# A change to a kernel

A Trainium2 kernel in raw Bass. Each change is traced through the code before it is run; then its result is given, and at the end why.

## The inputs

From the reference program:

~~~python
D_MODEL = 1024
BATCH = 1
SEQ = 512
DEPTH = 1
N_META = 16
BLOCK = 128
META_PAD = BLOCK - N_META
HEAD_DIM = 64
SB_HEADS = (D_MODEL // 2) // HEAD_DIM
RWKV_HEADS = (D_MODEL // 2) // HEAD_DIM
SB_WIDTH = SB_HEADS * HEAD_DIM
RWKV_WIDTH = RWKV_HEADS * HEAD_DIM
MIX_WIDTH = SB_WIDTH + RWKV_WIDTH
D_FF = 2816
W_LORA = 32
A_LORA = 32
G_LORA = 96
N_RWKV_COLS = 3 * RWKV_WIDTH + W_LORA + A_LORA + G_LORA
IN_COLS = 3 * SB_WIDTH + N_RWKV_COLS
RMS_EPS = 1e-6
LNX_EPS = 64e-5
GRID_W = 64
A_HEADS = 4
B_HEADS = 8
NA_ROWS_MAX = 8
NA_COLS = 16
C_HEADS = 8
C_KV_HEADS = 2
WINDOW = 128
T5_BUCKETS = 32
T5_MAX_DIST = 128
N_BRANCH = 3
BRANCH_W = 512
A_COLS = 3 * A_HEADS * 2 * HEAD_DIM
B_COLS = 3 * B_HEADS * HEAD_DIM
C_COLS = (C_HEADS + 2 * C_KV_HEADS) * HEAD_DIM
IN_COLS_2 = A_COLS + B_COLS + C_COLS
EPS = 1e-6
NEG = -1e30
_drawn_inputs = setup_inputs
def setup_inputs(seed=0):
    out = dict(first_inputs(seed))
    for name, value in second_inputs(seed + 1).items():
        if name != "x":
            out[name + "_2"] = value
    return out
def setup_inputs(seed=0):
    import zlib
    import numpy as np
    out = dict(_drawn_inputs(seed))
    spreads = {}
    factors = {'ffn1_norm': 4.651,
     'mix_norm': 2.909,
     'rwkv_w_up': 3.522,
     'rwkv_k_k': 20.167,
     'rwkv_k_a': 2.77,
     'rwkv_lnx_w': 21.291,
     'rwkv_lnx_b': 21.362,
     'ffn2_norm': 6.824,
     'lambda_q2_2': 4.614,
     'lambda_k2_2': 175.288,
     'subln_gain_2': 2.885,
     'sink_logits_2': 66.333,
     'norm_ffn2_2': 3.049}
    for name, (base, spread) in spreads.items():
        noise = np.random.default_rng([zlib.crc32(name.encode()), seed]).standard_normal(out[name].shape)
        drawn = base * np.exp(spread * noise) if base else spread * noise
        out[name] = __import__('jax').numpy.asarray(drawn.astype(out[name].dtype))
    for name, factor in factors.items():
        out[name] = (out[name] * factor).astype(out[name].dtype)
    return out
~~~

## The kernel

This version passes the check below. Parts that the changes do not touch are left out, as marked.

~~~python
import itertools
import math
from contextlib import ExitStack
import numpy as np
import concourse.bass as bass
from concourse import mybir
F32 = mybir.dt.float32
F32R = mybir.dt.float32r
ALU = mybir.AluOpType
ACT = mybir.ActivationFunctionType
AX = mybir.AxisListType
D = 1024
DT = D // 128
NM, SEQ = 16, 512
# ... lines 15 to 17 left out
FT = DFF // 128
# ... lines 19 to 23 left out
CH = 64
# ... lines 25 to 131 left out
class Weights:
    def __init__(self, dram):
# ... lines 134 to 143 left out
        self.done, ring, steps = {}, [], 0
        for stage in stages:
            if stage[0] == "ffn":
                f = stage[1]
                ring += ffn_ring(f)
                for kind, x, y in STEPS_OF_FFN:
                    if kind == "p" or kind == "down":
                        steps += 1
                        self.done[kind, f, x, y] = steps
            else:
                ring += [[unit] for unit in stage]
                for unit in stage:
                    steps += 1
                    self.done[unit] = steps
        self.items, self.at, self.half, self.freed = [], {}, [], []
        pairs, last = [], 0
        for held in ring:
            for x, item in enumerate(held):
# ... lines 162 to 164 left out
                if item[0] == "f":
                    self.half.append((NSPLIT, None))
                    value, last = last, self.done["p", item[1], item[2], 4]
# ... lines 168 to 176 left out
    def ends_of(self, held):
        step = {"c": 5, "d": 6, "e": 7, "g": 3}
        if len(held) == 2:
            return [self.done["p", f, n, step[kind]] for kind, f, n in held]
        if held[0][0] == "ab":
            _, f, n = held[0]
            return [self.done["p", f, n, 1], self.done["p", f, n, 2]]
        return [self.done[held[0]]] * 2
    def order_loads(self, dram):
# ... lines 186 to 195 left out
        for i, item in enumerate(self.items):
# ... lines 197 to 199 left out
            if kind == "ab":
# ... lines 201 to 203 left out
                if n == 0:
                    for x in range(NR, NR + NX):
                        free[x] = (self.done["p", f, 0, 5], ("t3_lo", t3_made(f, 3)), ("t4f", 4 * f + 4))
                a = min((0, 2, 4) if n > 1 else (0, 2), key=lambda x: max(free[x][0], free[x + 1][0]))
                ended = self.done["p", f, max(n - 1, 0), 6]
# ... lines 209 to 220 left out
SEMAPHORES = (
# ... lines 222 to 224 left out
    + ["w_hi", "w_lo", "w_used",
# ... lines 226 to 236 left out
GOES_ON = {"m1": ("lora", 8), "m2": ("knorm", 5), "gated": ("rkb", 4), "a_z": ("sb_z", 24),
# ... lines 238 to 240 left out
           "yh": ("kroot", 1), "over": ("kn", 1), "srec": ("lw", 0), "nt1": ("ran", 4), "nt2": ("am", 4),
           "fin": ("kp", 4), "a_sum": ("sb_scan", 8), "vr_sum": ("sb_diff", 8),
           "a_y": ("rk", 4), "a_den": ("chi", 4), "a_inv": ("rho", 4), "a_scl": ("bonus", 4),
           "a_nl": ("guard", 1), "vr_inv": ("rec", 1), "yl": ("ends", 4),
# ... lines 245 to 250 left out
        self.engine, self.sems, self.passed = engine, sems, {}
    def wait_ge(self, name, value):
        if value > self.passed.get(name, 0):
            self.passed[name] = value
            self.engine.wait_ge(self.sems[name], value + GOES_ON.get(name, ("", 0))[1])
def taken_in_turn(takes, slots):
    at = {}
    for i, (name, _) in enumerate(takes):
        at[name] = (i % slots, takes[i - slots][1] if i >= slots else ("load", 0))
    return at
def pairs_in_turn(takes, released, first=0):
    at = {}
    for i, (name, end) in enumerate(takes):
        pair = (first + i) % 4
        at[name] = (pair, (released[2 * pair], released[2 * pair + 1]))
        released[2 * pair] = released[2 * pair + 1] = end
    return at
ROOTS = [2, 4, 5, 8, 7, 10, 11, 12]
FFN = [(FULL, "ffn1_gate", "ffn1_up", "ffn1_down", 0, 0), (REAL, "ffn2_gate", "ffn2_up", "ffn2_down", 2, 2),
       (FULL, "ffn1_gate_2", "ffn1_up_2", "ffn1_down_2", 3, 4),
       (REAL, "ffn2_gate_2", "ffn2_up_2", "ffn2_down_2", 6, 6)]
ROWS_OF_GRID = "all tokens, halves of whole rows"
DOWN_PAIRS = [[3, 1, 2, 0, 1, 2, 3, 0], [3, 1, 0, 2, 3, 0, 1, 2], [3, 1, 2, 3, 0, 1, 2, 3], [3, 1, 0, 2, 3, 0, 1, 2]]
GATE_ORDER = [2, 3, 4, 5, 0, 1, 6, 7]
def mixer_units():
    units = [("a", h, i) for h in range(4) for i in range(4)]
    for p, i in itertools.product(range(4), range(4)):
        units += [("b", p, i), ("c", p, i)]
    return units
STEPS = {"PE": [(3, "turn"), (4, "values"), (0, "scores")],
         "ACT": [(3, "pt"), (1, "exp"), (5, "square"), (5, "yh")],
         "DVE": [(5, "out"), (1, "soft"), (2, "join"), (5, "yl")]}
def mixer_order(units, engine):
    return [(units[r - late], step) for r in range(len(units) + 5) for late, step in STEPS[engine]
            if 0 <= r - late < len(units)]
def mixer_counts(units):
    count, made = {}, {}
    def event(name, *keys):
        made[name] = made.get(name, 0) + 1
        for key in keys:
            count[name, key] = made[name]
    for u, step in mixer_order(units, "PE"):
        kind, h, i = u
        heads = kind in ("a", "b", "c")
        if step == "scores" and kind == "a":
            event("a_z", (u, 0))
        if step == "scores" and heads:
            event("a_z", (u, 1))
        if step == "turn":
            event("a_turn", u)
        if step == "values" and heads:
            event("a_val", u)
    for u, step in mixer_order(units, "ACT"):
        kind, h, i = u
        heads = kind in ("a", "b", "c")
        if step == "pt" and heads:
            event("a_pt")
            event("a_pt", u)
        if step == "exp" and heads:
            event("a_exp", (u, 0))
            event("a_exp", (u, 1))
            if kind == "c":
# ... lines 313 to 320 stand in the diff
            event("a_y", u)
        if step == "soft" and kind in ("a", "b", "c"):
            if kind in ("a", "c"):
                event("a_min", (u, 0))
                event("a_min", (u, 1))
            event("a_sum", (u, 0))
            event("a_sum", (u, 1))
            if kind == "c":
                event("a_sink", u)
        if step == "join" and kind in ("a", "b", "c"):
            if kind == "c":
                event("a_den", u)
            event("a_inv", u)
            if kind == "a":
                event("a_nl", u)
# ... lines 336 to 343 stand in the diff
    with ctx:
        S = {name: ctx.enter_context(nc.semaphore("s_" + name)) for name in SEMAPHORES}
        S.update({name: S[old] for name, (old, _) in GOES_ON.items()})
        base = -(-nc.sbuf_base // 32) * 32
        total_cols = (nc.sbuf_usable_end - base) // 4
        names = set()
        def place(name, at, *shape, dtype=F32):
            n = -(-int(np.prod(shape)) // 8) * 8
            assert at % 8 == 0 and at + n <= total_cols, (name, at, n, total_cols)
            while name in names:
                name += "_"
            names.add(name)
            t = nc.alloc_sbuf_tensor_at(name, [128, *shape], dtype, offset=base + 4 * at)
            return t[tuple(slice(None) for _ in range(len(shape) + 1))], at + n
        X, at = place("X", 0, DT, L)
        WR, at = place("WR", at, NR, SLOT)
        WH, at = place("WH", at, NSPLIT, SLOT, dtype=F32R)
        WL, at = place("WL", at, NSPLIT, SLOT, dtype=F32R)
        CST, at = place("CST", at, NCONST)
        VEC, at = place("VEC", at, NVEC)
# ... lines 364 to 372 left out
        FREE = at
# ... lines 374 to 398 left out
        PS = ctx.enter_context(nc.psum_tensor("PS", [128, 8, 512], F32))
# ... lines 400 to 438 left out
        def chunk_home(s, at, small):
# ... lines 440 to 443 left out
            if small is None:
# ... lines 445 to 469 left out
        VC, AFTER_V = place("VC", at, 5, 128)
# ... lines 471 to 474 left out
        YL, at = place("YL", AFTER_V, 8, SEQ, dtype=F32R)
# ... lines 476 to 485 left out
        YH, at = place("YH", FREE, 12, SEQ, dtype=F32R)
        MH, at = place("MH", at, DT, SEQ, dtype=F32R)
        ML_FIRST, _ = place("ML_FIRST", at, 2, SEQ, dtype=F32R)
        YL_C, at = place("YL_C", FREE + 22 * L, 4, SEQ, dtype=F32R)
# ... lines 490 to 502 left out
        def pcols(pair, R, lo=0, hi=128):
            return PS[lo:hi, 2 * pair:2 * pair + 2, 0:HALF] if R is FULL else PS[lo:hi, 2 * pair, 0:SEQ]
        def tcols(t, R):
            return t.rearrange("p (a b) -> p a b", a=2) if R is FULL else t[:, NM:L]
# ... lines 507 to 510 left out
        def spans(pair, R):
            if R is FULL:
                return [(PS[:, 2 * pair + a, 0:HALF], a * HALF, (a + 1) * HALF) for a in range(2)]
            if R is ROWS_OF_GRID:
# ... lines 515 to 517 left out
        U, DONE = W.at, W.done
# ... lines 519 to 645 left out
        count = mixer_counts(units)
        heads_of = [u for u in units if u[0] in ("a", "b", "c")]
        place_of = {u: k for k, u in enumerate(heads_of)}
        def ahead(u, n):
            k = place_of[u] - n
            return heads_of[k] if k >= 0 else None
# ... lines 652 to 655 left out
        def split_unit(i):
# ... lines 657 to 659 left out
            cols = slice(0, SLOT) if half is None else slice(512 * half, 512 * half + 512)
# ... lines 661 to 669 left out
        def pe_product(e, q, pair_name, parts, halves, R, done, ready=None, order=None):
# ... lines 671 to 673 left out
            for name, n in parts:
# ... lines 675 to 677 left out
                for k in order or range(n):
# ... lines 679 to 682 left out
                    for left, right in ((wh, hi), (wh, lo), (wl, hi)):
                        for bank, a, b in spans(pair, R):
                            last = e.matmul(bank, left[:, cols], right[:, a:b] if right.shape[1] == L else right,
                                            start=(kt == 0 and left is wh and right is hi),
                                            stop=(kt == total - 1 and left is wl))
                    kt += 1
                last.then_inc(S[done], 1)
        def norm_halves(k):
            return NHI[:, k, :], NLO[:, k, :]
        def tiles_in(R):
            return [(i, a, n) for i, (a, n) in enumerate(TOK) if R is FULL or i > 0]
# ... lines 694 to 717 left out
        def act_spread(e, q, s, R):
# ... lines 719 to 721 left out
            if R is FULL:
# ... lines 723 to 740 left out
        def act_split(e, q, i):
            if i < len(W.items):
                src = split_source(q, i)
                w = src.shape[1]
                q.wait_ge("w_used", W.freed[i])
                e.activation(split_unit(i)[0][:, 0:w], src, ACT.Copy).then_inc(S["w_hi"], 1)
        def dve_split(e, q, i):
            if i < len(W.items):
# ... lines 749 to 756 left out
                e.tensor_tensor(lo[:, 0:w], src, hi[:, 0:w].bitcast(F32), ALU.subtract).then_inc(S["w_lo"], 1)
# ... lines 758 to 762 left out
        def dve_sum(e, q, f, n, which):
# ... lines 764 to 767 left out
            before = (f, n - 1) if n else (f - 1, FT - 1)
            if b and which == 1:
                q.wait_ge("w_lo", U[("c", *before)] + 1)
                q.wait_ge("w_lo", U[("e", *before)] + 1)
            if b and which == 2:
                q.wait_ge("w_lo", U[("d", *before)] + 1)
            if b and which == 3:
                q.wait_ge("w_lo", U[("g", *before)] + 1)
# ... lines 776 to 804 left out
        def dve_gained(e, q, ng, gain, k, R):
            hi, lo, x = (tcols(t[:, k, :], R) for t in (NHI, NLO, X))
            q.wait_ge("n_hi", DT * ng + k + 1 - (2 if ng > 5 else 0))
            e.scalar_tensor_tensor(out=lo, in0=x, scalar=vec(gain, k), in1=hi.bitcast(F32), op0=ALU.mult,
                                   op1=ALU.subtract).then_inc(S["n_lo"], 1)
        GAINS, W_EPS, RCOL_1 = FOLD[:, 0:8], FOLD[:, 8:13], FOLD[:, 16:20]
        def wide(R):
            return HALF if R is FULL else SEQ // 2
        def half_of(t, R, x):
            a = HALF * x if R is FULL else NM + SEQ // 2 * x
            return t[:, a:a + wide(R)]
        def both_halves(t, R):
            return tcols(t, FULL) if R is FULL else t[:, NM:L].rearrange("p (a b) -> p a b", a=2)
# ... lines 818 to 823 left out
        def act_operands(e, q, f, k, square):
            R, g = FFN[f][0], gain_of(f, k)
            w, a, i = wide(R), NM if f == 2 else 0, k % 4
            if k < 4:
# ... lines 828 to 830 left out
                square()
# ... lines 832 to 839 left out
            square()
# ... lines 841 to 857 left out
        def dve_operands(e, q, f, k):
# ... lines 859 to 864 left out
            if k < 4:
                e.scalar_tensor_tensor(out=OPL[:, 0, k, a:w], in0=x0[:, a:w], scalar=g, in1=OPH[:, 0, k, a:w].bitcast(F32),
                                       op0=ALU.mult, op1=ALU.subtract).then_inc(S["n_lo"], 1)
                q.wait_ge("g12", 4 * f + k + 1)
                if f == 2:
                    e.tensor_tensor(T14[:, k, 0:a], META[:, 0, k, :], G12[:, k % 2, 0:a], ALU.subtract)
                e.scalar_tensor_tensor(out=T14[:, k, a:w], in0=x0[:, a:w], scalar=g, in1=G12[:, k % 2, a:w],
                                       op0=ALU.mult, op1=ALU.subtract).then_inc(S["t1f"], 1)
# ... lines 873 to 875 left out
            if f == 2:
                e.scalar_tensor_tensor(out=OPL[:, 1, i, a:w], in0=x0[:, a:w], scalar=g, in1=OPH[:, 1, i, a:w].bitcast(F32),
                                       op0=ALU.mult, op1=ALU.subtract)
                e.scalar_tensor_tensor(out=OPL[:, 2, i, 0:w], in0=x1, scalar=g, in1=OPH[:, 2, i, 0:w].bitcast(F32),
                                       op0=ALU.mult, op1=ALU.subtract).then_inc(S["n_lo"], 1)
            else:
                e.scalar_tensor_tensor(out=OPL[:, 1:3, i, 0:w], in0=both_halves(X[:, k, :], R), scalar=g,
                                       in1=OPH[:, 1:3, i, 0:w].bitcast(F32), op0=ALU.mult, op1=ALU.subtract).then_inc(S["n_lo"], 1)
# ... lines 884 to 887 left out
            e.scalar_tensor_tensor(out=T2F[:, i, 0:w], in0=x1, scalar=NEGS[:, f, k:k + 1], in1=T14[:, i, 0:w], op0=ALU.mult,
                                   op1=ALU.subtract).then_inc(S["t2f"], 1)
# ... lines 890 to 893 left out
            e.tensor_tensor(OPL[:, 4, i, 0:w], T2F[:, i, 0:w], OPH[:, 4, i, 0:w].bitcast(F32),
                            ALU.subtract).then_inc(S["t_lo"], 1)
# ... lines 896 to 899 left out
        def dve_first_low(e, q, f, k):
# ... lines 901 to 903 left out
            e.tensor_tensor(OPL[:, 3, k, 0:w], T14[:, k, 0:w], OPH[:, 3, k, 0:w].bitcast(F32),
                            ALU.subtract).then_inc(S["t_lo"], 1)
        def dve_third(e, q, f, i):
# ... lines 907 to 911 left out
            for sem, dst, row in (("t3f", T3F, i), ("t4f", T14, k)):
                if f == 2:
                    e.scalar_tensor_tensor(out=dst[:, i, 0:a], in0=META[:, 0, row, :], scalar=-1.0, in1=T2F[:, i, 0:a],
                                           op0=ALU.mult, op1=ALU.subtract)
                e.scalar_tensor_tensor(out=dst[:, i, a:w], in0=half_of(X[:, row, :], R, 0)[:, a:w], scalar=NEGS[:, f, row:row + 1],
                                       in1=T2F[:, i, a:w], op0=ALU.mult, op1=ALU.subtract).then_inc(S[sem], 1)
        def dve_third_low(e, q, f, i):
            w = wide(FFN[f][0])
            q.wait_ge("t3_hi", t3_made(f, i))
            e.tensor_tensor(OPL[:, 5, i, 0:w], T3F[:, i, 0:w], OPH[:, 5, i, 0:w].bitcast(F32),
                            ALU.subtract).then_inc(S["t3_lo"], 1)
        def dve_late_operands(e, q, f, part):
# ... lines 924 to 932 left out
            elif part == 1:
                q.wait_ge("t3_hi", 1)
                e.tensor_tensor(OPL[:, 5, :, 0:w], T3F[:, :, 0:w], OPH[:, 5, :, 0:w].bitcast(F32),
                                ALU.subtract).then_inc(S["t3_lo"], 1)
            if part == 2:
                q.wait_ge("t4_hi", f + 1)
                e.tensor_tensor(T4L[:, :, 0:w], T14[:, :, 0:w], T4H[:, :, 0:w].bitcast(F32), ALU.subtract).then_inc(S["t4_lo"], 1)
# ... lines 940 to 956 left out
        def dve_to_meta(e, q, m):
# ... lines 958 to 963 left out
            if m == 1:
                q.wait_ge("meta_hi", 2)
                for x in range(2):
                    e.tensor_tensor(OPL[:, x, :, 0:NM], META[:, 0, 4 * x:4 * x + 4], OPH[:, x, :, 0:NM].bitcast(F32),
                                    ALU.subtract).then_inc(S["meta_lo"], 1)
# ... lines 969 to 971 left out
        def pool_to_meta(e, q):
            for k in ADDED_BY_POOL[2]:
                for s, dst in ((3, ACC), (4, ACC_2)):
                    done = acc_after(s, k)
                    slot, _ = tmp_of["sq", s, k]
                    q.wait_ge("sq", 24 + 2 * k + s - 2)
                    q.wait_ge("acc", done - 2 if k > 1 else 0)
                    e.tensor_tensor(dst[:, NM:L], dst[:, NM:L], TMP[:, slot, NM:L], ALU.add).then_inc(S["acc"], 1)
        def pe_square_sums(e, q, f, src, k, opens=False):
# ... lines 981 to 984 left out
            for t in ((4, 3) if f == 2 else (s,)):
                R = FFN[f][0] if f != 2 or src is None and t == 4 else REAL
                at = PS[:, 2 * pair + 1, HALF:HALF + 5] if t != 3 else PS[:, 2 * pair + 1, HALF + 7:HALF + 12]
                if src is None:
# ... lines 989 to 998 left out
                elif src is not None:
# ... lines 1000 to 1067 left out
        def pe_step(e, q, f, n, s):
# ... lines 1069 to 1102 left out
            last.then_inc(S["w_used"], 1)
        def h_pair(R, j):
            at = 2 * j % HS
            hi, lo = (HH_A, HL_A) if at < HS // 2 else (HH_B, HL_B)
            cols = slice(0, L) if R is FULL else slice(NM, L)
# ... lines 1108 to 1111 left out
        def tmp_pair(R, j):
            return TMP[:, 2 * j % 4:2 * j % 4 + 2, (0 if R is FULL else NM):L]
        def du_tile(n, x):
            return TMPU[:, x, :] if n % 2 else TMP[:, (n + x) % 4, :]
        def pe_down(e, q, f, c, m, kind):
# ... lines 1117 to 1125 left out
            for t in range(FT - 2 if early and kind == "down" else first, FT - 2 if kind == "part" else end):
# ... lines 1127 to 1129 left out
                for left, right in ((wh, hi), (wh, lo), (wl, hi)):
                    for bank, a, b in spans(pair, R):
                        last = e.matmul(bank, left[:, cols], right[:, a:b], start=t == first and left is wh and right is hi,
                                        stop=t == end - 1 and left is wl, skip_group_check=True)
            if kind == "down":
                last.then_inc(S["w_used"], 1)
# ... lines 1136 to 1153 left out
        def act_hidden(e, q, f, n):
# ... lines 1155 to 1159 left out
            else:
                if 2 * j >= HS:
                    q.wait_ge("w_used", DONE["down", f, 0 if 2 * j - HS < CHUNKS[0][1] else 1, DT - 1])
                e.activation(h_pair(R, j)[0], tmp_pair(R, j), ACT.Copy).then_inc(S["h_hi"], 1)
        def act_ffn(e, q, f, after):
# ... lines 1165 to 1167 left out
            for step in STEPS_OF_FFN:
                kind, x, y = step
                b = FT * f + x
                if kind == "p" and y == 1:
# ... lines 1172 to 1177 left out
                    q.wait_ge("w_used", DONE["p", f, x, 1])
                    e.activation(half_of(du_tile(x, 0), R, 0), PS[:, du_bank(x, 1), 0:w], ACT.Copy).then_inc(S["r1"], 1)
                if kind == "p" and y == 5:
                    if x % 2 == 0:
                        q.wait_ge(*tmp_of["h", f, x + 1][1])
                    q.wait_ge("w_used", DONE["p", f, x, 5])
                    e.activation(half_of(du_tile(x, 1), R, 1), PS[:, du_bank(x, 5), 0:w], ACT.Copy).then_inc(S["r5"], 1)
                if kind == "p" and y == 6:
                    q.wait_ge("w_used", DONE["p", f, x, 6])
# ... lines 1187 to 1211 left out
        def dve_low_hidden(e, q, f, n):
# ... lines 1213 to 1215 left out
            e.tensor_tensor(lo, tmp_pair(R, j), hi.bitcast(F32), ALU.subtract).then_inc(S["h_lo"], 1)
# ... lines 1217 to 1227 left out
        def dve_second_tile(e, q, f, n):
# ... lines 1229 to 1231 left out
            q.wait_ge("w_used", DONE["p", f, n, 4])
# ... lines 1233 to 1239 left out
        def dve_down(e, q, f, c, m):
            R, s = FFN[f][0], FFN[f][5]
            done, t = 24 * f + 8 * c + m + 1, down_tile(c, m)
            q.wait_ge("w_used", DONE["down", f, c, m])
# ... lines 1244 to 1250 left out
            q.wait_ge("d_t", done)
            e.scalar_tensor_tensor(out=tcols(X[:, m, :], R), in0=tcols(t, R), scalar=0.5, in1=tcols(X[:, m, :], R),
                                   op0=ALU.mult, op1=ALU.add).then_inc(S["added"], 1)
        def dve_ffn(e, q, f, after):
# ... lines 1255 to 1258 left out
            for step in STEPS_OF_FFN:
# ... lines 1260 to 1268 left out
                if kind == "p" and y == 2:
                    t = half_of(du_tile(x, 0), R, 0)
                    q.wait_ge("r1", b + 1)
                    q.wait_ge("w_used", DONE["p", f, x, 2])
# ... lines 1273 to 1275 left out
                if kind == "p" and y == 7:
# ... lines 1277 to 1283 left out
                    q.wait_ge("w_used", DONE["p", f, x, 7])
# ... lines 1285 to 1287 left out
                if kind == "p" and y == 3:
                    t = half_of(du_tile(x, 0), R, 1)
                    q.wait_ge("r2", b + 1)
                    q.wait_ge("w_used", DONE["p", f, x, 3])
# ... lines 1292 to 1329 left out
        def pe_end_sums(e, q, x):
            for src in (ACC, LAST_SQUARES):
                for t in range(2):
                    a = NM + 256 * x + 128 * t
                    last = e.matmul(end_sums(x)[:, t:t + 1], src[:, a:a + 128], cst("ones", 128, 1),
                                    start=src is ACC and t == 0, stop=src is not ACC, skip_group_check=True)
# ... lines 1336 to 1392 left out
        def pe_values(e, q, name, cols):
# ... lines 1394 to 1397 left out
            for u in range(DT // per):
# ... lines 1399 to 1409 left out
                last.then_inc(S["w_used"], 1)
        def act_values(e, q, name, cols, dst, s, done, between=None):
# ... lines 1412 to 1416 left out
            q.wait_ge("w_used", DONE[name, units - 1])
            q.wait_ge("rt", ROOTS[s])
            for t, (a, n) in enumerate(TOK):
                pair, _ = pair_of[name, t // 2]
                e.activation(dst[0:n, t, :], PS[0:n, 2 * pair + t % 2, 0:cols], ACT.Copy,
                             scale=RCOL[0:n, t:t + 1]).then_inc(S[done], 1)
        def dve_head(e, q, name, sem, i, dst, by, s):
            q.wait_ge("w_used", DONE[name])
# ... lines 1425 to 1427 left out
        def dve_grid_head(e, q, name, i, at, by):
            pair, _ = pair_of["head", "qk2", i]
            q.wait_ge("w_used", DONE[name])
# ... lines 1431 to 1437 left out
        def pe_project_1(e, q):
            for j, name in enumerate(SHIFTED):
                pe_product(e, q, ("shift", j), [(name, DT)], norm_halves, FULL, "w_used",
# ... lines 1441 to 1454 left out
            for i, name in enumerate(heads_1):
                pe_product(e, q, ("head", "qk", i), [(name, DT)], norm_halves, FULL, "w_used")
# ... lines 1457 to 1564 left out
        def dve_shift(e, q, j, unit):
# ... lines 1566 to 1571 left out
            q.wait_ge("w_used", DONE[unit])
# ... lines 1573 to 1581 left out
            e.tensor_tensor(TMP[0:rows, slot, :], RAW[0:rows, r, 0:L], RAW[0:rows, r, 1:L + 1],
                            ALU.subtract).then_inc(S["sh_diff"], 1)
# ... lines 1584 to 1629 left out
        def act_exponents(e, q, c):
            inverse, decay, rate = WORK[c % 2]
            q.wait_ge("ran", c + 1)
            e.activation(inverse, decay, ACT.Exp, scale=math.exp(-0.5)).then_inc(S["dinv"], 1)
            q.wait_ge("dinv", c + 1)
            e.activation(decay, decay, ACT.Exp, scale=-math.exp(-0.5)).then_inc(S["dec"], 1)
# ... lines 1636 to 1671 left out
        def dve_kappa(e, q, c):
# ... lines 1673 to 1676 left out
            before = decay[:, NM:L].rearrange("p (a n) -> p a n", n=CH)[:, :, 0:CH - 1]
            e.tensor_tensor(chunks, chunks, before, ALU.mult).then_inc(S["kappa"], 1)
        def pool_prepare(e, q):
            q.wait_ge("w_used", DONE["in_wag", 0])
# ... lines 1681 to 1694 left out
        for kind, p in ("z", 0), ("z", 1), ("t", 0), ("z", 2), ("v", 0), ("t", 1), ("z", 3), ("v", 1), ("t", 2), ("v", 2), ("t", 3), ("v", 3):
# ... lines 1696 to 1698 left out
        def pe_breaking(e, q):
            q.wait_ge("v_out", 5)
            for kind, p, x, y in sb_order:
# ... lines 1702 to 1717 left out
                if kind == "t":
# ... lines 1719 to 1721 left out
                    for k, (i, j) in enumerate(sb_groups[y]):
                        first, w = (sb_at[i], NM) if j is None else (sb_at[i] + NM + 128 * j, 128)
# ... lines 1724 to 1761 left out
        def dve_breaking(e, q):
# ... lines 1763 to 1768 left out
            for h in range(NH):
# ... lines 1770 to 1777 left out
                e.tensor_tensor(KEEPS[:, h % 4, 0:1343], PROD[:, 1:1344], PROD[:, 0:1343],
                                ALU.subtract).then_inc(S["sb_diff"], 1)
# ... lines 1780 to 1962 left out
        def four(bank, w=64):
# ... lines 1964 to 2045 left out
                    e.tensor_tensor(STT, four(chunk_bank["update", c][0]), ST[:, c % 2], ALU.add).then_inc(S["grown"], 1)
# ... lines 2047 to 2123 left out
        def dve_head_norm(e, q):
# ... lines 2125 to 2127 left out
            for k in range(4):
                e.tensor_copy(YHI[:, k, NM:L], Y_S[:, k, NM:L]).then_inc(S["y_hi"], 1)
                q.wait_ge("y_hi", k + 1)
                e.tensor_tensor(YLO[:, k, NM:L], Y_S[:, k, NM:L], YHI[:, k, NM:L].bitcast(F32),
                                ALU.subtract).then_inc(S["y_lo"], 1)
# ... lines 2133 to 2146 left out
            def rest(c):
                q.wait_ge("y_hi", 4 + c + 1)
                e.tensor_tensor(YLO[:, 4 + c, NM:L], Y_R[:, c, NM:L], YHI[:, 4 + c, NM:L].bitcast(F32),
                                ALU.subtract).then_inc(S["y_lo"], 1)
# ... lines 2151 to 2158 left out
        def pe_out(e, q, name, halves, ready):
            parted = PARTED if name == "w_out" else 0
            for k in range(4, DT):
                for m in range(parted):
                    last = pe_out_part(e, q, m, k, False)
                    if k == DT - 1:
                        last.then_inc(S["w_used"], 1)
            for m in range(parted, DT):
                pe_product(e, q, (name, m), [((name, m), DT)], halves, REAL, "w_used", ready if m == 0 else None)
# ... lines 2168 to 2175 left out
        def dve_out(e, q, name, f, first):
            dve_negative(e, q, f)
            for m in range(DT):
# ... lines 2179 to 2182 left out
                q.wait_ge("w_used", DONE[name, m])
# ... lines 2184 to 2191 left out
        def pe_project_2(e, q):
            for i, name in enumerate(heads_2):
                pe_product(e, q, ("head", "qk2", i), [(name, DT)], norm_halves,
                           ROWS_OF_GRID if name[0] in ("b_q", "b_k", "b_v") else FULL, "w_used",
# ... lines 2196 to 2244 left out
        def dve_project_2(e, q):
# ... lines 2246 to 2266 left out
            lam_init = 0.8 - 0.6 * math.exp(-0.3 * 0)
# ... lines 2268 to 2271 left out
            e.scalar_tensor_tensor(out=SM[:, 4:5], in0=SM[:, 3:4], scalar=-lam_init, in1=SM[:, 2:3], op0=ALU.add,
                                   op1=ALU.subtract).then_inc(S["lam"], 1)
            e.tensor_scalar(SM[:, 5:6], vec("subln"), 1.0 - lam_init, None, ALU.mult).then_inc(S["lam"], 1)
        def pool_project_2(e, q):
# ... lines 2276 to 2295 left out
            q.wait_ge("w_used", DONE["c_v", 0])
# ... lines 2297 to 2300 left out
            used = s // 2 + 1
            return s % 2, ("hank%d" % (s % 2), 16 * used if s < 4 else 32 + 64 * (used - 2))
        def blocks_of(u):
            kind, h, i = u
            return 4 if kind == "a" else 2 if kind == "b" else min(i + 1, 3) - max(i - 1, 0) + 1
        def p_slot(u):
            return 2 * place_of[u] % 6
        def probs(u, x):
            kind, h, i = u
            if kind == "a":
                return P[:, p_slot(u) + x, :]
            total = NM + 128 * blocks_of(u)
            return P[:, p_slot(u):p_slot(u) + 2, :].rearrange("p a n -> p (a n)")[:, x * total:(x + 1) * total]
        def parts_of(u, x):
            w = 128 * blocks_of(u)
            return (slice(0, w), slice(w, w + NM)) if x == 0 else (slice(NM, NM + w), slice(0, NM))
        def score_banks(u):
            return [0, 1] if u[0] == "a" else [2 * (place_of[u] % 2) + x for x in range(2)]
        def out_bank_of(kind):
            return PS[:, 6 if kind == "b" else 7, :]
# ... lines 2321 to 2333 stand in the diff
            return NORMS[:, 0, place_of[u]:place_of[u] + 1]
        def window_of(u):
            kind, h, i = u
            if kind == "b":
                return slice(NM + 8 * SEEN[i], NM + 8 * SEEN[i] + 256)
            return slice(NM + 128 * max(i - 1, 0), NM + 128 * (min(i + 1, 3) + 1))
        def halves_of_heads(p):
            return [slice(HD * x, HD * x + HD) for x in range(2)]
        def value_tile(u, x, y):
            kind, h, i = u
            if kind == "c":
                g = h // 2
                return VC[:, 1 + max(i - 1, 0) + y, HD * g:HD * g + HD]
            cols = slice(128 * h + HD * x, 128 * h + HD * x + HD)
            if i in (0, 3):
                return VB[:, 1 + (2 if i == 3 else 0) + y, cols]
            return VBO[:, i - 1 + y, cols]
        def pe_mixers(e, q):
            q.wait_ge("qk2", 38)
            q.wait_ge("v_out2", 18)
            q.wait_ge("lam", 3)
            for u, step in mixer_order(units, "PE"):
                kind, h, i = u
                heads = kind in ("a", "b", "c")
                if step == "turn" and heads:
                    slot, n = p_slot(u), blocks_of(u)
                    q.wait_ge("a_scl", count["a_scl", u])
# ... lines 2361 to 2376 left out
                if step == "values" and heads:
                    slot, n, o = place_of[u] % 2, blocks_of(u), out_of(u)
                    q.wait_ge("a_pt", count["a_pt", u])
# ... lines 2380 to 2395 left out
                if step == "scores" and heads:
                    banks = score_banks(u)
                    if kind == "a":
                        for half in range(2):
                            cols = slice(half * HALF, (half + 1) * HALF)
                            if ahead(u, 1):
                                done = "a_sum" if half else "a_min"
                                q.wait_ge(done, count[done, (ahead(u, 1), 1)])
# ... lines 2404 to 2409 left out
                    else:
                        before = ahead(u, 1 if ahead(u, 2)[0] == "a" and ahead(u, 1)[0] == "a" else 2)
                        q.wait_ge("a_sum", count["a_sum", (before, 1)])
# ... lines 2413 to 2418 left out
        def act_mixers(e, q):
            for u, step in mixer_order(units, "ACT"):
                kind, h, i = u
                heads = kind in ("a", "b", "c")
                if step == "pt" and heads:
                    slot, n = place_of[u] % 2, blocks_of(u)
                    q.wait_ge("a_turn", count["a_turn", u])
                    if ahead(u, 2):
                        q.wait_ge("a_val", count["a_val", ahead(u, 2)])
# ... lines 2428 to 2431 left out
                        e.activation(PT[:, slot, 0:512], PS[:, 4, :], ACT.Copy).then_inc(S["a_pt"], 1)
                    meta = NM if kind == "a" else 2 * NM
                    q.wait_ge("pad", 2)
                    e.activation(PT[0:meta, slot, 768:896], PS[0:meta, 5, 384:512], ACT.Copy).then_inc(S["a_pt"], 1)
                if step == "exp" and heads:
                    for x in range(2):
                        p = probs(u, x)
                        q.wait_ge("a_sum", count["a_sum", (u, x)])
                        into = l_first(u) if kind == "a" and x == 0 else stat(u, 2, x)
                        e.activation(p, p, ACT.Exp, bias=stat(u, 0, x), scale=-1.0, accum_out=into).then_inc(S["a_exp"], 1)
                    if kind == "c":
                        q.wait_ge("a_sink", count["a_sink", u])
                        e.activation(stat(u, 3, 0, 2), stat(u, 3, 0, 2), ACT.Exp).then_inc(S["a_sexp"], 1)
                if step == "square" and kind == "a":
                    k = place_of[u]
                    q.wait_ge("a_y", count["a_y", u])
                    if ahead(u, 1):
                        q.wait_ge("a_sq", count["a_sq", ahead(u, 1)])
                    e.activation(SQUARED, OA[:, k, :], ACT.Square, accum_out=NORMS[:, 1, k:k + 1]).then_inc(S["a_sq"], 1)
                if step == "yh" and u == units[-2]:
# ... lines 2452 to 2464 stand in the diff
            q.wait_ge("a_z", count["a_z", (u, 0 if kind == "a" else 1)])
            if ahead(u, 3):
                q.wait_ge("a_turn", count["a_turn", ahead(u, 3)])
            if kind == "a":
                strip, loaded = strip_of(u)
                q.wait_ge(*loaded)
                for half in range(2):
                    cols = slice(half * HALF, (half + 1) * HALF)
                    bias = backwards(strip, 527 + 128 * i - half * HALF, [(1, HALF)])
                    q.wait_ge("a_z", count["a_z", (u, half)])
                    for x in range(2):
                        if half:
                            q.wait_ge("a_min", count["a_min", (u, x)])
                        e.tensor_tensor_reduce(P[:, slot + x, cols], PS[:, 2 * half + x, 0:HALF], bias, -1.0,
                                               stat(u, 1, x) if half else -3 * NEG, ALU.add, ALU.min,
                                               stat(u, 1 - half, x)).then_inc(S["a_sum" if half else "a_min"], 1)
            if kind == "b":
                b = 4 * h + i
                q.wait_ge("rpb%d" % (b % 3), 16 * (b // 3 + 1))
                q.wait_ge("bias", 2)
# ... lines 2485 to 2487 left out
            if kind == "c":
# ... lines 2489 to 2499 left out
                for x in range(2):
                    q.wait_ge("a_min", count["a_min", (u, x)])
# ... lines 2502 to 2505 left out
                q.wait_ge("a_sum", count["a_sum", (u, 1)])
                e.tensor_tensor(stat(u, 3, 0, 2), stat(u, 0, 0, 2), SINK[:, 2 * h:2 * h + 2],
                                ALU.add).then_inc(S["a_sink"], 1)
        def dve_low(e, k):
            e.scalar_tensor_tensor(out=NLO[:, k, NM:L], in0=X[:, k, NM:L], scalar=vec("norm_mix_2", k),
                                   in1=NHI[:, k, NM:L].bitcast(F32), op0=ALU.mult, op1=ALU.subtract).then_inc(S["n_lo"], 1)
        def dve_mixers(e, q):
# ... lines 2513 to 2515 left out
            for u, step in mixer_order(units, "DVE"):
                kind, h, i = u
                heads = kind in ("a", "b", "c")
                if step == "out" and kind == "a":
                    q.wait_ge("a_val", count["a_val", u])
                    e.tensor_copy(OA[:, place_of[u], :], out_of(u)).then_inc(S["a_y"], 1)
                if step == "soft" and heads:
                    dve_soft(e, q, u)
                if step == "join" and kind == "a":
                    slot = p_slot(u)
                    q.wait_ge("a_exp", count["a_exp", (u, 1)])
                    e.reciprocal(stat(u, 4, 1), stat(u, 2, 1)).then_inc(S["a_inv"], 1)
                    q.wait_ge("lam", 4)
                    q.wait_ge("a_inv", count["a_inv", u])
                    e.scalar_tensor_tensor(out=stat(u, 3, 1), in0=stat(u, 4, 1), scalar=SM[:, 4:5], in1=l_first(u),
                                           op0=ALU.mult, op1=ALU.mult).then_inc(S["a_nl"], 1)
                    q.wait_ge("a_nl", count["a_nl", u])
                    e.scalar_tensor_tensor(out=P[:, slot, :], in0=P[:, slot + 1, :], scalar=stat(u, 3, 1),
                                           in1=P[:, slot, :], op0=ALU.mult, op1=ALU.add).then_inc(S["a_scl"], 1)
                if step == "join" and kind in ("b", "c"):
                    q.wait_ge("a_exp", count["a_exp", (u, 1)])
                    if kind == "c":
                        q.wait_ge("a_sexp", count["a_sexp", u])
                        e.tensor_tensor(stat(u, 2, 0, 2), stat(u, 2, 0, 2), stat(u, 3, 0, 2),
                                        ALU.add).then_inc(S["a_den"], 1)
                        q.wait_ge("a_den", count["a_den", u])
                    e.reciprocal(stat(u, 4, 0, 2), stat(u, 2, 0, 2)).then_inc(S["a_inv"], 1)
                    q.wait_ge("a_inv", count["a_inv", u])
                    for x in range(2):
                        e.tensor_scalar(probs(u, x), probs(u, x), stat(u, 4, x), None, ALU.mult).then_inc(S["a_scl"], 1)
                if step == "yl" and u == units[-2]:
                    q.wait_ge("a_turn", 47)
                    q.wait_ge("a_sum", count["a_sum", (units[-1], 1)])
                    for n, k in enumerate(GATE_ORDER[0:2]):
                        e.tensor_scalar(NHI[:, k, NM:L], X[:, k, NM:L], vec("norm_mix_2", k), None,
                                        ALU.mult).then_inc(S["hi_first"], 1)
                        q.wait_ge("hi_first", n + 1)
                        dve_low(e, k)
# ... lines 2554 to 2570 stand in the diff
                before = ("a", s - 2, 3) if s < 6 else ("c", s - 6, 3)
                q.wait_ge("a_sum", count["a_sum", (before, 1)])
            pieces = [(0, h, 0, [[1, 912]], 0, 912)] if kind == "a" else []
            for x in range(0 if kind == "a" else 2):
                pieces += [(1, 4 + 2 * h + x, 256, [[1, 384]], 448 * x, 384),
                           (0, 4 + 2 * h + x, 512, [[128, 4], [1, NM]], 448 * x + 384, 4 * NM)]
            for row, head, first, dims, at, n in pieces:
                src = bass.AP(tensor=bias_rows.tensor, offset=(row * 12 + head) * NREL + first, ap=[[1, 128]] + dims)
                dst = HANK[:, s % 2, at:at + n]
                if len(dims) == 2:
                    dst = dst.rearrange("p (a b) -> p a b", b=dims[1][1])
                e.dma_start(dst, src).then_inc(S["hank%d" % (s % 2)], 16)
        def sync_bias(e, q, b):
            if b >= 3:
                q.wait_ge("a_sum", count["a_sum", (("b", (b - 3) // 4, (b - 3) % 4), 1)])
            slot = BIAS[:, b % 3, 0:1]
            windows = bass.AP(tensor=slot.tensor, offset=slot.offset, ap=[list(slot.ap[0]), [288, 2], [1, 256]])
            e.dma_start(windows, dram["rpb_windows"][b // 4, b % 4]).then_inc(S["rpb%d" % (b % 3)], 16)
        def sync_mixers(e, q):
            q.wait_ge("w_used", DONE["c_v", 0])
            q.wait_ge("rows", 16)
            for h in range(2):
                sync_strip(e, q, "a", h)
            for b in range(3):
                sync_bias(e, q, b)
            for kind, h in (("a", 2), ("a", 3), ("c", 0), ("c", 1)):
                sync_strip(e, q, kind, h)
            for b in range(3, 16):
                sync_bias(e, q, b)
                if b in (6, 10):
                    sync_strip(e, q, "c", 2 if b == 6 else 3)
        def late_bank(h):
            return PS[:, 2 * h + 1, :]
        def pe_gates(e, q):
            for m in range(DT):
# ... lines 2606 to 2612 stand in the diff
                                last = e.transpose(late_bank(h)[:, 128 * y:128 * y + 128], OA[:, 4 * h + y, :], cst("ident"))
                            last.then_inc(S["a_turn"], 1)
                    pe_product(e, q, ("g_gate", t), [(("w_gate_2", b * DT + m), DT)], norm_halves, REAL, "w_used",
                               (lambda k: ("n_lo", 5 * DT + k + 1)) if t == 0 else None,
# ... lines 2617 to 2623 stand in the diff
                act_gained(e, q, "norm_mix_2", k, REAL)
            q.wait_ge("vr_sum", 2)
            e.activation(NORMS[:, 2, :], NORMS[:, 2, :], ACT.Sqrt, scale=1.0 / 128).then_inc(S["vr_root"], 1)
            for m in range(DT):
                for j, b in enumerate(BRANCHES):
                    t, (slot, _) = 3 * m + j, tmp_of["g", m, j]
                    tt = TMP[:, slot, 0:SEQ]
                    act_split(e, q, U["w_gate_2", b * DT + m] + 2)
                    if t == 2:
                        for h in range(4):
                            q.wait_ge("a_turn", 48 + h + 1)
                            e.activation(YH[:, h, :], late_bank(h), ACT.Copy, scale=SM[:, 5:6]).then_inc(S["yh"], 1)
                    act_split(e, q, U["w_branch_2", b * DT + m] + 2)
                    q.wait_ge("g_scaled", t + 1)
                    e.activation(tt, tt, ACT.Sigmoid).then_inc(S["g_sig"], 1)
                q.wait_ge("g_sum", 2 * m + 2)
                e.activation(MH[:, m, :], tt, ACT.Copy).then_inc(S["m_hi"], 1)
        def dve_gates(e, q):
            for n, k in enumerate(GATE_ORDER[4:]):
                q.wait_ge("n_hi", DT * 5 + n + 3)
                dve_low(e, k)
            q.wait_ge("a_sq", 16)
            e.tensor_tensor(NORMS[:, 2, :], NORMS[:, 0, :], NORMS[:, 0, :], ALU.mult).then_inc(S["vr_sum"], 1)
            q.wait_ge("vr_sum", 1)
            e.scalar_tensor_tensor(out=NORMS[:, 2, :], in0=NORMS[:, 2, :], scalar=128 * EPS, in1=NORMS[:, 1, :],
                                   op0=ALU.mult, op1=ALU.add).then_inc(S["vr_sum"], 1)
            for m in range(DT):
                for j, b in enumerate(BRANCHES):
                    t, (slot, free) = 3 * m + j, tmp_of["g", m, j]
                    tt = TMP[:, slot, 0:SEQ]
                    gate, branch = ("w_gate_2", b * DT + m), ("w_branch_2", b * DT + m)
# ... lines 2655 to 2661 stand in the diff
                    dve_split(e, q, U[branch] + 2)
                    if t == 0:
                        q.wait_ge("vr_root", 1)
                        e.reciprocal(NORMS[:, 3, :], NORMS[:, 2, :]).then_inc(S["vr_inv"], 1)
                        q.wait_ge("vr_inv", 1)
                        for h in range(4):
                            oa, by = OA[:, 4 * h:4 * h + 4, :], NORMS[:, 3, 4 * h:4 * h + 4]
                            by = bass.AP(tensor=by.tensor, offset=by.offset, ap=[list(by.ap[0]), [1, 4], [0, 128]])
                            e.tensor_tensor(oa, oa, by, ALU.mult).then_inc(S["f_scl"], 1)
                    q.wait_ge("w_used", DONE[gate])
                    q.wait_ge(*free)
                    e.tensor_tensor(tt, PS[:, 2 * pair_of["g_gate", t][0], 0:SEQ], RT[:, NM:L],
                                    ALU.mult).then_inc(S["g_scaled"], 1)
                    q.wait_ge("g_sig", t + 1)
                    q.wait_ge("w_used", DONE[branch])
                    e.tensor_tensor(tt, tt, PS[:, 2 * pair_of["g_branch", t][0], 0:SEQ],
                                    ALU.mult).then_inc(S["g_prod"], 1)
                    if j > 0:
                        q.wait_ge("g_prod", t + 1)
                        q.wait_ge("g_sum", 2 * m + j - 1)
                        e.tensor_tensor(tt, tt, TMP[:, tmp_of["g", m, j - 1][0], 0:SEQ], ALU.add).then_inc(S["g_sum"], 1)
                q.wait_ge("m_hi", m + 1)
                e.tensor_tensor(ML[m], tt, MH[:, m, :].bitcast(F32), ALU.subtract).then_inc(S["m_lo"], 1)
# ... lines 2685 to 2886 left out
~~~

## The check

Each version is built for the chip and then run in the instruction-level simulator with its race detector on. The run must end, and the outputs must be finite and agree with the reference within bounds. A version can fail by a data race, a semaphore race, a deadlock, NaN or inf, wrong values, a read of memory that it has not written, or a refusal by the build. The simulator fills memory that was never written with NaN and refuses most reads of bytes that still belong to an earlier tile.

## Change 1, to the kernel above

~~~diff
--- before.py
+++ after.py
@@ -313,8 +313,8 @@
                 event("a_sexp", u)
         if step == "square" and kind == "a":
             event("a_sq", u)
-        if step == "yh" and kind in ("b", "c") and i == 3:
-            event("yh", (4 if kind == "b" else 8) + h)
+        if step == "yh" and kind in ("b", "c"):
+            event("yh", u)
     for u, step in mixer_order(units, "DVE"):
         kind, h, i = u
         if step == "out" and kind == "a":
@@ -336,8 +336,8 @@
             else:
                 event("a_scl")
             event("a_scl", u)
-        if step == "yl" and kind in ("b", "c") and i == 3:
-            event("yl", (4 if kind == "b" else 8) + h)
+        if step == "yl" and kind in ("b", "c"):
+            event("yl", u)
     return count
 def build(nc, dram, out):
     ctx = ExitStack()
@@ -2321,13 +2321,21 @@
         def out_of(u):
             kind, h, i = u
             return PS[:, 6 + place_of[u] % 2, 0:128] if kind == "a" else out_bank_of(kind)[:, 128 * i:128 * i + 128]
+        def out_part(u):
+            o = out_of(u)
+            return o.rearrange("p (c r) -> p c r", r=8) if u[0] == "b" else o
+        def y_part(t, u):
+            kind, h, i = u
+            if kind == "b":
+                return t[:, 4 + h, :].rearrange("p (r c) -> p c r", r=8)[:, 16 * i:16 * i + 16, :]
+            return (YL_C[:, h, :] if t is YL else t[:, 8 + h, :])[:, 128 * i:128 * i + 128]
         def out_free(u):
             kind, h, i = u
             if kind == "a":
                 return ("a_y", count["a_y", ahead(u, 2)] if ahead(u, 2) else 0)
             if h == 0:
                 return ("a_y", 15 if kind == "b" else 16)
-            return ("yl", count["yl", (4 if kind == "b" else 8) + h - 1])
+            return ("yl", count["yl", (kind, h - 1, i)])
         def stat(u, field, x, n=1):
             return STAT[:, place_of[u] % 6, field, x:x + n]
         def l_first(u):
@@ -2452,13 +2460,9 @@
                     q.wait_ge("a_turn", 48)
                     for k in GATE_ORDER[2:4]:
                         act_gained(e, q, "norm_mix_2", k, REAL)
-                if step == "yh" and kind in ("b", "c") and i == 3:
+                if step == "yh" and kind in ("b", "c"):
                     q.wait_ge("a_val", count["a_val", u])
-                    if kind == "b":
-                        e.activation(YH[:, 4 + h, :].rearrange("p (r c) -> p c r", r=8),
-                                     out_bank_of(kind).rearrange("p (c r) -> p c r", r=8), ACT.Copy).then_inc(S["yh"], 1)
-                    else:
-                        e.activation(YH[:, 8 + h, :], out_bank_of(kind), ACT.Copy).then_inc(S["yh"], 1)
+                    e.activation(y_part(YH, u), out_part(u), ACT.Copy).then_inc(S["yh"], 1)
         def dve_soft(e, q, u):
             kind, h, i = u
             banks, slot = score_banks(u), p_slot(u)
@@ -2554,17 +2558,10 @@
                     for n, k in enumerate(GATE_ORDER[2:4]):
                         q.wait_ge("n_hi", DT * 5 + n + 1)
                         dve_low(e, k)
-                if step == "yl" and kind in ("b", "c") and i == 3:
-                    k = (4 if kind == "b" else 8) + h
-                    q.wait_ge("yh", count["yh", k])
-                    if kind == "b":
-                        e.tensor_tensor(YL[:, k, :].rearrange("p (r c) -> p c r", r=8),
-                                        out_bank_of(kind).rearrange("p (c r) -> p c r", r=8),
-                                        YH[:, k, :].bitcast(F32).rearrange("p (r c) -> p c r", r=8),
-                                        ALU.subtract).then_inc(S["yl"], 1)
-                    else:
-                        e.tensor_tensor(YL_C[:, h, :], out_bank_of(kind), YH[:, k, :].bitcast(F32),
-                                        ALU.subtract).then_inc(S["yl"], 1)
+                if step == "yl" and kind in ("b", "c"):
+                    q.wait_ge("yh", count["yh", u])
+                    e.tensor_tensor(y_part(YL, u), out_part(u), y_part(YH, u).bitcast(F32),
+                                    ALU.subtract).then_inc(S["yl"], 1)
         def sync_strip(e, q, kind, h):
             s = h if kind == "a" else 4 + h
             if s >= 2:
@@ -2606,7 +2603,7 @@
                 for j, b in enumerate(BRANCHES):
                     t = 3 * m + j
                     if t == 2:
-                        q.wait_ge("yl", 8)
+                        q.wait_ge("yl", 32)
                         for h in range(4):
                             q.wait_ge("f_scl", h + 1)
                             for y in range(4):
@@ -2617,7 +2614,7 @@
                                GATE_ORDER if t == 0 else None)
                     pe_product(e, q, ("g_branch", t), [(("w_branch_2", b * DT + m), 4)],
                                lambda k, b=b: (YH[:, 4 * b + k, :], YL_C[:, k, :] if b == 2 else YL[:, 4 * b + k, :]), REAL,
-                               "w_used", (lambda k, b=b: ("yl", count["yl", 4 * b + k] if b else 9 + k)) if m == 0 else None)
+                               "w_used", (lambda k, b=b: ("yl", count["yl", ("abc"[b], k, 3)] if b else 33 + k)) if m == 0 else None)
         def act_gates(e, q):
             q.wait_ge("a_val", 48)
             for k in GATE_ORDER[4:]:
@@ -2655,7 +2652,7 @@
                     dve_split(e, q, U[gate] + 2)
                     if t == 2:
                         for h in range(4):
-                            q.wait_ge("yh", 8 + h + 1)
+                            q.wait_ge("yh", 32 + h + 1)
                             e.scalar_tensor_tensor(out=YL[:, h, :], in0=late_bank(h), scalar=SM[:, 5:6],
                                                    in1=YH[:, h, :].bitcast(F32), op0=ALU.mult,
                                                    op1=ALU.subtract).then_inc(S["yl"], 1)
~~~

### Trace

1. The diff, hunk by hunk.
 - `mixer_counts`, ACT and DVE: one `yh` and one `yl` event per b or c unit, keyed by `u`. Before, there was one per head at i == 3.
 - Helpers: `out_part` (banks 6 and 7) and `y_part` (rows of YH, YL, YL_C) are new. `out_free` now names `(kind, h - 1, i)`.
 - `act_mixers`: YH is written in quarters of 128 columns after each unit's `a_val`.
 - `dve_mixers`: YL or YL_C is written in quarters after each unit's `yh`.
 - `pe_gates`: constant 8 becomes 32, and 9 + k becomes 33 + k. The key becomes `("abc"[b], k, 3)`.
 - `dve_gates`: the `yh` wait goes from 8 + h + 1 to 32 + h + 1.

2. Counts. `mixer_units` gives 16 a units (places 0 to 15), then b and c alternating (places 16 to 47). That is 32 b/c units, so `yh` and `yl` reach 32 in the mixers. `act_gates` adds four `yh` increments, 33 to 36, matching `32 + h + 1`. `dve_gates` adds four `yl` increments, matching `33 + k`. In `pe_gates`, `"abc"[1]` is "b" and `"abc"[2]` is "c", and every key (kind, k, 3) exists. DVE issues these operations in unit order and ScalarE/VectorE queues are strict FIFO, so the count at i == 3 covers quarters 0 to 2. The `GOES_ON` bases (1 for yh, 4 for yl) are added inside `wait_ge` and do not depend on the totals. These counts close.

3. Shapes and columns. For b, i = 2: `out_of(u)` is bank 6, columns 256:384; `out_part` views it as 16 by 8. `y_part(YH, u)` views the 512-column row as [c = 64, r = 8] and takes c 32:48. The old whole-row form mapped bank column 8c + r to the same row position, so c 32:48 comes from columns 256:384. For i = 3, c is 48:64 from columns 384:512. For c, the copy is straight at 128i. `t is YL` selects YL_C for the low part, and any other t takes row 8 + h of YH. The values land where the old ones did. ScalarE and VectorE may read fp32 PSUM, and `e.tensor_tensor` has one PSUM input and one SBUF input, which is legal.

4. Deadlock question. `out_free((b, 1, 0))`, place 24, waits for `yl` of place 16. With "yl" 5 late and "values" 4 late, place 16's yl is in DVE round 21 and place 24's values in PE round 28. yl(16) needs yh(16), which needs a_val(16) from PE round 20. For the last head, place 46 waits for place 38, again 8 back. Every printed wait points to an earlier round. The `a_turn` 47 and 48 waits at `units[-2]`, place 46, concern turns in PE rounds 49 and 50, while their `a_scl` producers are DVE joins in rounds 48 and 49, before the round 51 step. No cycle shows.

5. Bank question: may PE write bank 6 while ACT or DVE reads another quarter of it? `out_bank_of` puts all b outputs in bank 6 and all c outputs in bank 7. Take u = (b, 0, 0), place 16, and the next b unit v = (b, 0, 1), place 18.
 - ACT in round 21 follows `[(3, "pt"), (1, "exp"), (5, "square"), (5, "yh")]`: pt(18), exp(20), then yh(16). Thus `a_pt` of v is raised before yh(16) is even issued.
 - yh(16) waits for `a_val` of place 16 and reads bank 6, columns 0:128.
 - PE in round 22 does turn(19), then values(18). Values(18) waits for `count["a_pt", u]` of place 18, and the `out_free` rule gives `("a_y", 15)` since h == 0. Both can be met with yh(16) still pending.
 - Values(18) then writes bank 6, columns 128:256.

6. Does any other edge order them? Turn(19) waits for `a_scl` of place 19. Its producer is the DVE join in round 21, listed as `(5, "out"), (1, "soft"), (2, "join"), (5, "yl")`, so join(19) comes before yl(16). That join needs `a_exp` of place 19, made in ACT round 20, also before yh(16). Scores(21) in PE round 21 wait for `a_sum` of place 19, which is older still. None of these printed waits implies yh(16) or yl(16).

7. Steady state: v = (b, 1, 1), place 26, has `out_free` = yl of (b, 0, 1), place 18. The reads in question are yh(24) and yl(24) on bank 6. A wait for yl(18) does not reach yl(24). At a head boundary, (b, 1, 0), place 24, waits only for yl(16), while yh(22) and yl(22) of (b, 0, 3) may still read bank 6. The c units repeat this in bank 7: (c, 0, 1), place 19, against yh(17) and yl(17).

8. What protected the old version? Its only reads came at i == 3, after the `a_val` of the last quarter, so all four writes of the head were over. The next head's `out_free` named the previous head's single yl, and that yl followed yh. Both halves of that protection are gone: reads now fall between the head's writes, and the wait is keyed per quarter.

9. Do disjoint columns rescue it? The Trainium skill's PSUM page says that two engines on one bank and 32-partition quadrant at once raise `PSUM_COLLISION` even at different columns, and that the semaphore guard must be by bank rather than by address. The reads span all 128 partitions, so any values matmul into the bank shares a quadrant. The bits cleared by a group's first matmul do not disturb the quarter's data, so the fault is concurrency and not a lost sum.

10. ACT against DVE in the same bank: yh(18) needs only `a_val` of place 18 and not yl(16), while yl(16) on DVE reads bank 6. This is a second unordered pair. Reads against reads count as collisions in the same page.

11. SBUF timing. YH row 4 is now first written at place 16 instead of 22. Since yh(16) follows a_val(16), all PE work for the a units is over, because matmuls complete in order. Whether YH, YL or YL_C overlies b or c operands still to be used depends on placements left out; nothing is concluded from it. The body of the values step is also partly left out; the `out_free` function and the `a_pt` wait are what is printed, and an extra wait there is not assumed.

12. Weighing. Counts, shapes and progress close. The standing fault is the missing bank-level order: PE values(k + 2) against ACT yh(k) and DVE yl(k), on banks 6 and 7, from place 18 on. The rounds place them next to each other, so an overlap is likely as well as unordered. It would be met during the mixers, before any output is compared. The forecast is a PSUM bank conflict, reported as a data race; the remaining doubt is the hidden part of the values step.

Verdict before the run: it fails with a data race (chance of passing: 17 in 100).

### Result

The version failed with a data race.

~~~text
PsumBankConflict: PSUM bank conflict (core 0): PE WRITE(PS) and the earlier Activation READ(PS) both use PSUM bank 6, partitions 0-31, and nothing orders them: the earlier instruction is Activation instruction #1307 and engine PE is only synchronized with Activation instructions through #1304.
Prior Instruction I-4195 : ACT Activation out=[dt.float32r@YH_144_set+2048:[[6144, 128], [1, 16], [64, 8]]] in=[dt.float32@PS_set+3072:[[4096, 128], [1, 128]], 0, 1, 0] func=ActivationFunctionType.Copy  update:S[s_kroot]++1
Current Instruction I-20862 :  PE Matmult out=[dt.float32@PS_set+3200:[[4096, 128], [1, 128]]] in=[dt.float32@PT_150_set+768:[[1792, 128], [1, 128]], dt.float32@VMB_139_set:[[768, 128], [1, 128]]] start_tensor_calc=True stop_tensor_calc=False tile_size=(128, 128) tile_position=(0, 0) 
~~~

## Trying a fix

Step 5 found it. Activation #1307 reads PS+3072, bank 6 columns 0:128, into YH+2048: yh(16). PE writes PS+3200, columns 128:256: values(18), synchronized only through #1304. Each b or c values step must wait for the yl two places back, head boundaries and bank 7 included.

~~~diff
--- before.py
+++ after.py
@@ -2385,4 +2385,6 @@
                 if step == "values" and heads:
                     slot, n, o = place_of[u] % 2, blocks_of(u), out_of(u)
+                    if place_of[u] > 17:
+                        q.wait_ge("yl", count["yl", ahead(u, 2)])
                     q.wait_ge("a_pt", count["a_pt", u])
                     q.wait_ge(*out_free(u))
~~~

The yl two places back follows its yh, so one wait orders the write after both readers. The next yh waits for a_val, which now also puts it after that yl. Values(k) is in PE round k + 4 and yl(k - 2) in DVE round k + 3, so no cycle appears. The doubt is what the first fault may hide: earlier YH and YL writes over left-out placements, and left-out waits on old yl or yh totals. Chance of passing: 77 in 100.

The patched version passed the check.

The run confirms that the inserted wait suffices for the check; the patched version was not run on a chip. It cures the fault and keeps every quarter-wise write. The matmul now comes after the reads of its bank, and so also after the DVE work queued before that `yl`. "Each b or c values step" is too wide: places 16 and 17 have an a unit two back, hence `place_of[u] > 17`. For later heads `out_free` still names `(kind, h - 1, i)`, an older `yl` that the inserted wait already covers.

## Why change 1 failed

The rule comes from the Trainium skill's PSUM page: order accesses by bank and quadrant, not by column. The old kernel read a b or c head's outputs from their bank only at i == 3, after the head's last `a_val`, and the next head waited for that single `yl`. A chip is exposed too: the page says a TensorE write meeting a ScalarE read in one bank and quadrant raises `PSUM_COLLISION`, and the read mostly returns wrong data.

The trace in hindsight. The forecast was right. Steps 5 and 6 decided it.

Step 4 is false in "Every printed wait points to an earlier round": yl(16) waits for yh(16) and exp(20) waits for soft(20), all in round 21. These waits still form no cycle.

Step 10 is false for the pair it names. ACT's exp(21), round 22, waits for soft(21), which follows yl(16) in the DVE queue, and yh(18) comes in ACT round 23. The last units have no later exp: no printed wait puts yh(46) after yl(44) or yh(47) after yl(45). In the patched version their `a_val` does.

Step 11 is false in "all PE work for the a units is over": `pe_gates` still transposes `OA` into `late_bank(h)` for four heads.

Steps 11 and 12 left hidden placements and the values body open. The message settles that no hidden wait ordered this pair, and the passing run reported nothing from the placements or from left-out waits on the old totals. The DVE side, yl(16) against values(18), was a second unordered pair, unreported: yl(16) follows yh(16), so nothing that left PE unordered with yh(16) could put it after yl(16); the patched version orders it, and the head boundaries of step 7 as well.

To carry over. When a PSUM bank's single late read is split into reads between writes of the same bank and quadrant, check that each next matmul is ordered after the previous part's readers on every engine, and that reads by different engines are ordered too, though the columns differ.
